# A change to a kernel

A Trainium2 kernel in raw Bass. Each change is traced through the code before it is run; then its result is given, and at the end why.

## The inputs

From the reference program:

~~~python
D_MODEL = 1024
BATCH = 1
SEQ = 256
DEPTH = 2
NSA_HEADS = 8
NSA_GROUPS = 2
NSA_HPG = NSA_HEADS // NSA_GROUPS
NSA_DK = 64
NSA_DV = 64
CMP_BLOCK = 32
CMP_STRIDE = 16
SLC_BLOCK = 64
N_SELECT = 16
WINDOW = 512
MLA_HEADS = 8
MLA_NOPE = 64
MLA_ROPE = 32
MLA_V = 64
MLA_Q_RANK = 384
MLA_KV_RANK = 256
ROPE_THETA = 10000.0
D_FF = 2816
N_MOD = 9
Q_BLOCK = 128
NORM_EPS = 1e-6
IN_SPLITS = (
    NSA_HEADS * NSA_DK,
    NSA_GROUPS * NSA_DK,
    NSA_GROUPS * NSA_DV,
    NSA_GROUPS * NSA_DK,
    NSA_GROUPS * NSA_DV,
    NSA_GROUPS * NSA_DK,
    NSA_GROUPS * NSA_DV,
    3 * NSA_HEADS,
    MLA_Q_RANK,
    MLA_KV_RANK,
    MLA_ROPE,
    2 * D_MODEL,
)
IN_TOTAL = sum(IN_SPLITS)
N_MIXERS = 2
N_A_LAYERS = (DEPTH + 1) // 2
N_B_LAYERS = DEPTH // 2
RMS_EPS = 1e-6
LRU_WIDTH = D_MODEL
LRU_HEADS = 4
LRU_BLOCK = LRU_WIDTH // LRU_HEADS
CONV_WIDTH = 4
LRU_C = 8.0
RWKV_HEAD = 64
RWKV_HEADS = D_MODEL // RWKV_HEAD
DECAY_LORA = 64
AAA_LORA = 64
GATE_LORA = 128
def setup_inputs(seed=0):
    out = dict(first_inputs(seed))
    for name, value in second_inputs(seed + 1).items():
        if name != "x":
            out[name + "_2"] = value
    return out
def setup_inputs(seed=0):
    import zlib
    import numpy as np
    out = dict(_drawn_inputs(seed))
    spreads = {}
    factors = {'cmpk_pe': 3.374,
     'mla_q_norm': 8.0,
     'mla_kv_norm': 5.332,
     'a_conv_b_2': 2.81,
     'a_gate_b_2': 8.0,
     'b_w1_2': 8.0,
     'b_w2_2': 8.0,
     'b_a0_2': 2.907,
     'b_a1_2': 2.999,
     'b_a2_2': 3.08,
     'b_gn_b_2': 33.685,
     'a_b_in_2': 3.126,
     'b_gn_g_2': 2.667}
    for name, (base, spread) in spreads.items():
        noise = np.random.default_rng([zlib.crc32(name.encode()), seed]).standard_normal(out[name].shape)
        drawn = base * np.exp(spread * noise) if base else spread * noise
        out[name] = __import__('jax').numpy.asarray(drawn.astype(out[name].dtype))
    for name, factor in factors.items():
        out[name] = (out[name] * factor).astype(out[name].dtype)
    return out
~~~

## The kernel

This version passes the check below. Parts that the changes do not touch are left out, as marked.

~~~python
import numpy as np
import concourse.bass as bass
from concourse import mybir
from contextlib import ExitStack
F32 = mybir.dt.float32
F32R = mybir.dt.float32r
ALU = mybir.AluOpType
ACT = mybir.ActivationFunctionType
AX = mybir.AxisListType
P = 128
D = 1024
S = 256
KD = D // P
QT = S // P
DEPTH = 2
DFF = 2816
KF = DFF // P
NMOD = 9
HEADS = 8
GROUPS = 2
HPG = HEADS // GROUPS
DK = 64
CMP_BLOCK, CMP_STRIDE = 32, 16
NCMP = S // CMP_STRIDE - CMP_BLOCK // CMP_STRIDE + 1
NOPE, ROPE = 64, 32
QH = NOPE + ROPE
# ... lines 27 to 29 left out
EPS = 1e-6
# ... lines 31 to 35 left out
RH, RN = 16, 64
# ... lines 37 to 40 left out
FF2 = 4 * D
KF2 = FF2 // P
GN_EPS = 64e-5
E_HALF = float(np.exp(-0.5))
# ... lines 45 to 51 stand in the diff
AHEAD = SPLITS - 1
def constant_columns():
# ... lines 54 to 58 left out
    half = ROPE // 2
# ... lines 60 to 89 left out
def packed(parts):
    at, n = {}, 0
    for k, w in parts:
        at[k] = (n, n + w)
        n += w
    return at, n
CONSTS = constant_columns()
ATTN = [k for k in CONSTS if k in ("cos", "sin") or k.startswith(("causal", "alibi", "cmp"))]
DELTA = ["before", "upto", "eye", "levels", "within"]
# ... lines 99 to 105 stand in the diff
            ("w0", KD), ("a0", KD), ("k_k", KD), ("k_a", KD), ("r_k", KD), ("gn_g", KD), ("gn_b", KD)]
VEC_AT, VEC_W = packed(VEC_COLS)
def bcast(x, n):
    return x.unsqueeze(len(x.shape)).broadcast_to((*x.shape, n))
# ... lines 110 to 112 left out
class Ledger:
# ... lines 114 to 117 left out
        self.taken = 0
    def sem(self, name):
        if name not in self.sems:
            self.sems[name] = self.ctx.enter_context(self.nc.semaphore(name))
        return self.sems[name]
    def did(self, name, key, also=(), by=1):
        kind = "bank_filled" if name.endswith("_raw") or name in FILLED else name
        self.counts[kind] = self.counts.get(kind, 0) + by
        for event in ((name, key), *also):
            assert event not in self.events, event
            self.events[event] = (kind, self.counts[kind], self.taken)
        return self.sem(kind), by
    def of(self, name, key):
        if self.seen is None:
            return self.sem("first_writing"), 1
        sem, count, taken = self.seen[(name, key)]
        if (name, key) in self.events:
            taken = self.events[(name, key)][2]
        if not self.fixed:
            self.taken = max(self.taken, taken)
        return self.sem(sem), count
def program(nc, dram, out, seen, stream):
    ctx = ExitStack()
    with ctx:
        led = Ledger(nc, ctx, seen)
        did, of = led.did, led.of
        order = []
        kinds, split_no = [], {}
        def ahead(taken):
            last, n, cut = None, max(taken - 1, 0), 0
# ... lines 148 to 154 stand in the diff
            return n
        def sb(name, shape, dtype=F32):
            return ctx.enter_context(nc.sbuf_tensor(name, shape, dtype))
# ... lines 158 to 160 left out
        ring = sb("weight_ring", [P, RING, CW])
        w_lo = nc.alloc_sbuf_tensor_at("weight_lower", [P, RING, CW], F32R, offset=ring_at)
        w_hi = sb("weight_upper", [P, SPLITS, CW], F32R)
        X = sb("x_t", [P, KD, S])
        xn = sb("xn_t", [P, KD, S])
        xn_hi = sb("xn_upper", [P, KD, S], F32R)
        free_at = next_place() - 4 * KD * S
        delta_consts = nc.alloc_sbuf_tensor_at("delta_consts", [P, DELTA_W], F32, offset=next_place())
        xn_hl = [xn_hi, sb("xn_lower", [P, KD, S], F32R)]
# ... lines 170 to 176 stand in the diff
        nmax = sb("nmax", [P, 2, HPG])
        den = sb("den", [P, 2, HPG])
        stat = sb("stat", [P, 4, QT * RH])
# ... lines 180 to 191 left out
        def parts(name, *starts, n=KD):
# ... lines 193 to 203 left out
        v_mla = tall(QT, HEADS * DK)
# ... lines 205 to 211 left out
        rope_tmp = take(2 * S)
# ... lines 213 to 219 stand in the diff
        qh = hid[:, MERGE:MERGE + HEADS, :]
# ... lines 221 to 275 left out
        def vec(name, i=0, n=1):
            a = VEC_AT[name][0]
            return vecs[:, a + i:a + i + n]
        def mods(l, seg, k, n=1):
# ... lines 280 to 283 left out
        ident, ones = const("ident"), const("ones")
# ... lines 285 to 294 left out
        PV_OF = {u: i for i, pv in enumerate(PV) for u in pv[3]}
        MERGES_FIRST = 4
        def merge_bank(m):
# ... lines 298 to 323 stand in the diff
                    sp.wait_ge(*of("weights_used", n - RING))
                sp.dma_start(ring[:, n % RING, 0:w], dram[name][i][:, 0:w]).then_inc(
                    led.sem(f"weights_in_{n % RING}"), 16)
            sp.wait_ge(*of("x_final", ((DEPTH - 1, 5), KD - 1)))
            sp.dma_start(out, X[:, :, :]).then_inc(*did("out_stored", 0, by=16))
            sp.wait_ge(*of("out_stored", 0))
        @block.tensor
        def _(pe):
            led.taken, led.fixed = 0, True
            readers = {}
            def refill(*banks):
                for b in banks:
                    for event in readers.pop(b, ()):
                        pe.wait_ge(*of(*event))
            def take_chunk(name, i, w, kind):
                order.append((name, i, w))
                kinds.append(kind)
                led.taken = len(order)
                return len(order) - 1
# ... lines 343 to 353 left out
            def arrived(name, i, w=CW):
                n = take_chunk(name, i, w, "whole")
                pe.wait_ge(led.sem(f"weights_in_{n % RING}"), 16 * (n // RING + 1))
                return ring[:, n % RING, 0:w], ("weights_used", n)
            def mm(o, w, r, first, last):
                return nc.tensor.matmul(o, w, r, start=first, stop=last)
            turn = [0]
            def next_bank(n=4):
                turn[0] += 1
# ... lines 363 to 401 stand in the diff
                pe.wait_ge(*of("squares", (n, k)))
# ... lines 403 to 420 left out
            def project(name, i, x, done, readers_of, b=None):
                w, *used = cut(name, i)
                b = next_bank() if b is None else b
                for k in range(KD):
                    mn = mm3(cols(b), w, k, [part[:, k, :] for part in x], k == 0, k == KD - 1)
# ... lines 426 to 433 stand in the diff
                        mn = mm3(cols(b), w, k, [part[:, k, :] for part in x], k == 0, k == KD - 1)
                        if k == KD - 1:
# ... lines 436 to 449 stand in the diff
                        if m % TILES == 0:
                            wc, *used = cut(name, i0 + m // TILES)
                        if f == 0 and hidden is not None:
# ... lines 453 to 458 left out
                        elif ends:
# ... lines 460 to 482 stand in the diff
                done = "in_raw"
                items = [("w_in", l * 29 + i, (done, (l, i)), [("latent", (l, i)), ("squares", (("m", l), i))])
# ... lines 485 to 491 stand in the diff
                        for i in range(a, b):
                            pe.wait_ge(*of("squares", (("m", l), i)))
                            mn = mm(bank[:, 4 + t, c:c + 1], wk[:, i, t * P:(t + 1) * P],
                                    ones[:, 0:1], i == a, i == b - 1)
# ... lines 496 to 501 stand in the diff
                for c in range(4):
                    mn = mm(cols(4, P, c * P), ones, diag[:, c, :], True, True)
                mn.then_inc(*did("rstd", ("m", l)))
                readers[4] = [("rstd_read", ("m", l))]
# ... lines 506 to 511 stand in the diff
                        for t, b in ((0, b0), (1, b1)):
                            mm(cols(b, TOKW - ROPE), xn[:, k, t * P:(t + 1) * P],
# ... lines 514 to 517 left out
                    mn.then_inc(*did("tok_raw", (l, c), also=[used]))
# ... lines 519 to 522 left out
                refill(6, 7)
                if l == 0:
                    pe.wait_ge(*of("w2_in", 0))
# ... lines 526 to 531 stand in the diff
                            for i in range(CMP_STRIDE):
                                mn = mm(bank[0:DK, 6 + g, v * CMP_STRIDE:v * CMP_STRIDE + NCMP],
# ... lines 534 to 536 left out
                        mn.then_inc(*did("cmp_raw", (l, v, c), also=[used]))
                readers[6] = [("cmp_hidden", (l, 0))]
# ... lines 539 to 544 stand in the diff
                    for e in range(2):
                        h = 2 * p2 + e
                        for k in range(KKV):
                            mn = mm(bank[0:DK, b, e * S:(e + 1) * S],
                                    w[:, k * 512 + h * DK:k * 512 + (h + 1) * DK],
                                    latent_n[:, KQ + k, :], k == 0, k == KKV - 1)
# ... lines 551 to 556 stand in the diff
                    for k in range(KKV):
                        mn = mm(cols(b, 512), latent_n[:, KQ + k, t * P:(t + 1) * P],
                                w[:, k * 512:(k + 1) * 512], k == 0, k == KKV - 1)
                    mn.then_inc(*did("uv_raw", (l, t), also=[used] if t == 1 else []))
# ... lines 561 to 575 left out
                for p2 in range(HEADS // 2):
                    b = next_bank()
                    for e in range(2):
                        for k in range(KQ):
                            if m % TILES == 0:
                                w, used = arrived("w_uq", l * 3 + m // TILES, TILES * QH)
# ... lines 582 to 595 left out
                mm(bank[rr, b, 0:S], const("rot")[rr, :], rope_k[rr, :], True, True).then_inc(
# ... lines 597 to 649 left out
                def unit_values(i):
# ... lines 651 to 660 left out
                    for j in range(HPG):
                        parts = []
# ... lines 663 to 697 left out
                for c in range(4):
                    for name, x, first in (("w_a", oa_hl, 0), ("w_b", ob_hl, 4)):
# ... lines 700 to 703 left out
                        for e in range(2):
                            f = 2 * c + e
                            b = next_bank()
                            for k in range(4):
                                j = e * 4 + k
                                mn = mm3(cols(b), w, j, [part[:, k, :] for part in x], k == 0, k == 3)
                            mn.then_inc(*did(name + "_raw", (l, f), also=used if e else []))
# ... lines 711 to 719 stand in the diff
                ffn(3 * l + 2, l, "ffn2", 3 * l + 2, 3 * l + 3)
# ... lines 721 to 726 left out
            def recurrent(i):
# ... lines 728 to 731 left out
                for g in range(2):
                    for h in range(LRU_HEADS):
                        for e in range(2):
# ... lines 735 to 744 left out
                            mn.then_inc(*did("lru_gate_raw", (g, f), also=used if f % 4 == 3 else []))
# ... lines 746 to 749 left out
            def mem_keys(i):
                for f in range(KD):
                    w, used = arrived("c_w_kv", i * KD + f)
# ... lines 753 to 757 left out
                    mn.then_inc(*did("mem_k_raw", (i, f), also=[used]))
                    readers[b] = [("mem_k", (i, f))]
                    held["mem_k_raw", (i, f)] = b
            def mem_values(i):
                for e in range(2):
                    bs = [2 * e, 2 * e + 1]
                    refill(*bs)
                    for k in range(KD):
                        if k % 2 == 0:
                            w, used = arrived("c_w_v", (i * 2 + e) * KD // 2 + k // 2)
# ... lines 768 to 770 left out
                        if k == KD - 1:
                            mn.then_inc(*did("mem_v_raw", (i, e), also=[used]))
                        elif k % 2:
                            mn.then_inc(*did("chunk_used", (i, "v", e, k), also=[used]))
# ... lines 775 to 847 left out
            def delta_mixer(i):
# ... lines 849 to 852 left out
                for j, wd in ((3, RN), (4, RN), (5, P)):
                    w, used = arrived("lora1", j - 3, KD * wd)
# ... lines 855 to 862 left out
                    w, used = arrived("lora2", j - 3)
# ... lines 864 to 882 left out
            def delta_core():
# ... lines 884 to 892 left out
                for n in range(4):
                    q, b = n // 2, 4 * (1 - n % 2)
                    refill(*range(b, b + 4))
                    for j in range(4):
                        k = 4 * (n % 2) + j
                        for m, src in enumerate((bt, kt_)):
                            for e in range(2):
                                ts = slice(q * P + e * CH, q * P + (e + 1) * CH)
                                for p in range(2):
                                    at = j % 2 * S + m * P
# ... lines 903 to 907 left out
                def in_pairs(b, lhs, rhs, q, done, w=CH):
                    n = 512 // w
                    half = RH // 2
# ... lines 911 to 1012 left out
                def through(c, lhs, rhs, b, done):
# ... lines 1014 to 1019 left out
                    mn.then_inc(*did(done, c))
# ... lines 1021 to 1038 left out
            for i in range(DEPTH):
# ... lines 1040 to 1050 left out
                if i + 1 < DEPTH:
                    squares_of_two((i + 1, 0))
        @block.vector
# ... lines 1054 to 1060 stand in the diff
                    worked[0] = n + 1
                    if kinds[n] == "cut":
                        j = split_no[n]
                        dve.wait_ge(*of("weight_upper", j))
                        V.tensor_tensor(w_lo[:, n % RING, :], ring[:, n % RING, :],
                                        w_hi[:, j % SPLITS, :].bitcast(F32), ALU.subtract).then_inc(
# ... lines 1067 to 1102 stand in the diff
                    last = V.tensor_scalar(root[:, 0, t:t + 1], bank[:, 4 + t, 0:1], 1.0 / cnt, EPS,
                                           ALU.mult, ALU.add)
                    last.then_inc(*did("mean", (n, t), also=[("mean_square", n)] if t else []))
# ... lines 1106 to 1110 left out
                                    ALU.mult).then_inc(*did("diag", (n, t), also=[("rstd_diag", n)] if t else []))
# ... lines 1112 to 1117 stand in the diff
                            *did(event, (n, k), also=[("rstd_read", n)] if k == KD - 1 else []))
                    if k >= LAG and event == "scaled":
                        lower(xn_hl, k - LAG, xn[:, k - LAG, :], ("normed_upper", (n, k - LAG)),
                              ("normed_lower", (n, k - LAG)))
            def squares_add(n, k):
# ... lines 1123 to 1126 left out
                V.tensor_tensor(src[:, 0, :], src[:, 0, :], src[:, k, :], ALU.add).then_inc(
                    *did("squares_added", (n, k)))
            def residual(s, gain, n):
                for f in range(KD):
                    dve.wait_ge(*due("down_raw", (s, f)))
                    b = held["down_raw", (s, f)]
                    V.scalar_tensor_tensor(X[:, f, :], cols(b), gain(f), X[:, f, :], ALU.mult,
                                           ALU.add).then_inc(*did("residual", (s, f)))
                    if f >= 2:
                        squares_add(n, f - 1)
            def ffn(s, l, which, norm):
# ... lines 1138 to 1147 left out
            def mix(l, s, norm):
# ... lines 1149 to 1151 left out
                for v in range(2):
                    dve.wait_ge(*due("kv", (l, v)))
                    x = kv_t[:, v, :].rearrange("p (n i) -> p i n", i=CMP_STRIDE)
                    for c in range(2):
                        a = c * CMP_STRIDE
                        pe_ = vec("pe", (l * 2 + v) * CMP_BLOCK + a, CMP_STRIDE)
                        V.tensor_tensor(blocks_pe[:, v, a:a + CMP_STRIDE, :], x[:, :, c:c + NCMP],
                                        bcast(pe_, NCMP), ALU.add).then_inc(
# ... lines 1160 to 1162 left out
                for t in range(QT):
                    for c, cnt in enumerate((QRANK, KVRANK)):
                        last = V.tensor_scalar(root[:, 0, 2 * c + t:2 * c + t + 1],
                                               bank[:, 4 + t, c:c + 1], 1.0 / cnt, EPS, ALU.mult, ALU.add)
                        last.then_inc(*did("mean", (n, t, c), also=[("mean_square", n)] if t + c == 2 else []))
# ... lines 1168 to 1182 left out
                V.tensor_scalar(gates[:, :, :], gates[:, :, :], 1.0, None, ALU.add).then_inc(*did("gate_den", l))
# ... lines 1184 to 1272 left out
                for c in range(4):
                    for name in ("w_a", "w_b"):
                        for e in range(2):
# ... lines 1276 to 1284 left out
                            else:
# ... lines 1286 to 1288 left out
                                V.tensor_tensor(xn[:, f, :], xn[:, f, :], silu[:, e, :], ALU.add).then_inc(
                                    *did("merged", (s, f)))
                                if f:
                                    lower(xn_hl, f - 1, xn[:, f - 1, :], ("merged_upper", (s, f - 1)),
# ... lines 1293 to 1319 stand in the diff
                dve.wait_ge(*due("rstd", n))
# ... lines 1321 to 1328 left out
            def added(n, gain, event="x_added"):
# ... lines 1330 to 1334 left out
                for k in range(KD):
                    dve.wait_ge(*due("mixed_n", (n, k)))
                    V.tensor_tensor(X[:, k, :], X[:, k, :], t_out[:, k, :], ALU.add).then_inc(
# ... lines 1338 to 1341 left out
            def step(ins, also=()):
# ... lines 1343 to 1420 left out
            def delta_mixer(i):
# ... lines 1422 to 1489 left out
                def used(name, m, out_t, src, op):
# ... lines 1491 to 1517 left out
            def delta_core():
# ... lines 1519 to 1527 left out
                    V.tensor_tensor(of_heads(lak, n), ps[:, 1, 0], mask("before"), ALU.mult).then_inc(
                        *did("mats_part", (n, 0)))
# ... lines 1530 to 1574 left out
                for c in (1, 2):
# ... lines 1576 to 1578 left out
                    at = lambda x: x.rearrange("p (b k) t -> p b k t", b=2)
# ... lines 1580 to 1584 left out
                    V.tensor_tensor(state[:, c + 1], state[:, c + 1], gain_w[:, c], ALU.add).then_inc(
                        *did("state", c + 1))
                    if c == 1:
                        ts = slice(3 * CH, 4 * CH)
                        dve.wait_ge(*due("y_read_raw", 3))
                        V.tensor_tensor(y_read[:, :, ts], chunk_bank(7), ar[:, 1, :, ts], ALU.add).then_inc(
                            *did("y_read", 3))
                for c in range(1, NCH):
# ... lines 1593 to 1598 left out
                    V.tensor_tensor(x, ps, x, ALU.add).then_inc(
# ... lines 1600 to 1634 left out
            work_ahead(len(kinds))
        @block.scalar
# ... lines 1637 to 1643 stand in the diff
                    worked[0] = n + 1
                    if kinds[n] == "cut":
                        j = split_no[n]
                        act.wait_ge(led.sem(f"weights_in_{n % RING}"), 16 * (n // RING + 1))
                        if j >= SPLITS:
                            act.wait_ge(*of("cut_used", j - SPLITS))
                        A.activation(w_hi[:, j % SPLITS, :], ring[:, n % RING, :], ACT.Copy).then_inc(
                            *did("weight_upper", j))
# ... lines 1652 to 1658 stand in the diff
                A.activation(dst[0][:, k, :], src, ACT.Copy).then_inc(*did(*done))
            def squares(n, ready):
                for k in range(KD):
                    if ready is not None:
                        act.wait_ge(*due(*ready(k)))
                    A.activation(sq[:, k, :], X[:, k, :], ACT.Square).then_inc(*did("squares", (n, k)))
            def root_of(n, w=2):
                act.wait_ge(*due("mean_square", n))
                A.activation(root[:, 1, 0:w], root[:, 0, 0:w], ACT.Sqrt).then_inc(*did("root", n))
            def shift(n, sh):
                for k in range(KD):
                    act.wait_ge(*due("scaled", (n, k)))
                    A.activation(xn[:, k, :], xn[:, k, :], ACT.Identity, bias=sh(k)).then_inc(
                        *did("normed", (n, k)))
                    upper(xn_hl, k, xn[:, k, :], ("normed", (n, k)), ("normed_upper", (n, k)))
            def ffn(s):
                for f in range(KF + 1):
                    if f < KF:
# ... lines 1677 to 1679 left out
                        A.activation(silu[:, f % 2, :], cols(held["gate_raw", (s, f)]), ACT.Silu).then_inc(
# ... lines 1681 to 1684 left out
            def mix(l, s):
# ... lines 1686 to 1770 left out
                for f in range(KD):
# ... lines 1772 to 1782 stand in the diff
                    shift(n, lambda k: mods(l, 3 * s3, k))
                    if n == 0:
                        act.dma_start(attn_consts, dram["attn_consts"]).then_inc(
                            *did("attn_consts_in", 0, by=16))
                        act.dma_start(w2[:, :, :], dram["w2"]).then_inc(*did("w2_in", 0, by=16))
# ... lines 1788 to 1793 left out
            def squares2(n, src, ready):
                for k in range(KD):
                    if ready is not None:
                        act.wait_ge(*due(*ready(k)))
                    A.activation(t_sq[:, k, :], src[:, k, :], ACT.Square).then_inc(*did("squares", (n, k)))
            def evac(raw, key, dst, done, func=ACT.Copy, ps=None, **more):
                act.wait_ge(*due(raw, key))
                A.activation(dst, cols(held[raw, key]) if ps is None else ps, func, **more).then_inc(
# ... lines 1802 to 1959 left out
            act.dma_start(slot[10], dram["mem"]).then_inc(*did("mem_in", 0, by=16))
# ... lines 1961 to 1985 left out
            work_ahead(len(kinds))
        @block.gpsimd
        def _(pool):
# ... lines 1989 to 2007 stand in the diff
                    w = 1 if p2 < 0 else 2
                    pool.wait_ge(*of("rot_raw", (l, p2)))
                    x = rope_k[rr, :].rearrange("p (h t) -> p h t", h=1) if p2 < 0 else qh[rr, 2 * p2:2 * p2 + 2, :]
                    G.tensor_tensor(x, x, bcast_mid(const("cos")[rr, :], w), ALU.mult).then_inc(
                        *did("rope_cos", (l, p2)))
                    if p2 == 0:
                        pool.wait_ge(*of("rope_k", l))
                        G.tensor_copy(kh[rr, :, :], bcast_mid(rope_k[rr, :], HEADS)).then_inc(*did("k_mla", l))
                for u in range(NU):
                    kind, g, q = UNITS[u]
                    w = width(kind, q)
# ... lines 2019 to 2025 stand in the diff
                    G.tensor_tensor(kt_, kt_, k_t, ALU.mult).then_inc(*did("k_scaled", 0))
                    for n in range(4):
                        pool.wait_ge(*of("lab", n))
                    for n in range(LEVELS):
                        for q in range(QT):
# ... lines 2031 to 2034 left out
                            G.tensor_tensor(mi[:, q], lab[:, q], bcast_mid(lv, RH), ALU.mult).then_inc(
                                *did("level", (n, q)))
                for q in range(QT):
                    pool.wait_ge(*of("mem_rden", (i, q)))
                    G.tensor_tensor(sc2[:, q], sc2[:, q], bcast(den[:, q, :], S), ALU.mult).then_inc(
                        *did("mem_probs", (i, q)))
    return led.events, order
def tiles(w):
    k, f = w.shape
    t = w.reshape(k // P, P, f // P, P).transpose(2, 0, 1, 3)
    return np.ascontiguousarray(t.reshape(-1, TILES, P, P).transpose(0, 2, 1, 3)).reshape(-1, P, CW)
def columns(v):
    return v.reshape(-1, P).T
def laid_out(x):
    a = {k: np.asarray(v) for k, v in x.items()}
    L = range(DEPTH)
    cut = np.cumsum([0, 512, 128, 128, 128, 128, 128, 128, 24, QRANK, KVRANK, ROPE, 2 * D])
# ... lines 2052 to 2055 left out
    d["x"] = a["x"][0].T.reshape(KD, P, S).transpose(1, 0, 2)
    d["consts"] = np.concatenate([CONSTS[k] for k in CONSTS if k not in ATTN + DELTA], 1)
    d["delta_consts"] = np.concatenate([CONSTS[k] for k in DELTA], 1)
# ... lines 2059 to 2065 stand in the diff
             "mem_norm_2", "a_conv_w_2", "a_conv_b_2", "a_b_in_2", "a_gate_b_2", "a_lambda_2",
             "a_b_out_2", "b_mu_2", "b_w0_2", "b_a0_2", "b_k_k_2", "b_k_a_2", "b_r_k_2",
# ... lines 2068 to 2074 stand in the diff
    d["w_in"] = each(lambda l: tiles(np.concatenate(
        [w[l][:, cq], w[l][:, ckv], w[l][:, kc], w[l][:, vc], w[l][:, ks], w[l][:, kw],
# ... lines 2077 to 2108 left out
def build(scrap, nc, shapes):
    seen, stream = None, []
    for target in (*scrap, nc):
        dram = {k: target.dram_tensor(k + "_dram", s, F32, kind="ExternalInput").ap()
# ... lines 2113 to 2125 left out
~~~

## The check

Each version is built for the chip and then run in the instruction-level simulator with its race detector on. The run must end, and the outputs must be finite and agree with the reference within bounds. A version can fail by a data race, a semaphore race, a deadlock, NaN or inf, wrong values, a read of memory that it has not written, or a refusal by the build. The simulator fills memory that was never written with NaN and refuses most reads of bytes that still belong to an earlier tile.

## Change 1, to the kernel above

~~~diff
--- before.py
+++ after.py
@@ -45,7 +45,7 @@
 HEAP = 112 * 256
 TILES = 8
 CW = TILES * P
-RING = 9
+RING = 8
 SPLITS = 4
 FIRST = 3
 LAG = 2
@@ -99,7 +99,7 @@
 CONST_AT, CONST_W = packed([(k, v.shape[1]) for k, v in CONSTS.items() if k not in ATTN + DELTA])
 ATTN_AT, ATTN_W = packed([(k, CONSTS[k].shape[1]) for k in ATTN])
 DELTA_AT, DELTA_W = packed([(k, CONSTS[k].shape[1]) for k in DELTA])
-VEC_COLS = [("b_ada", DEPTH * NMOD * KD), ("c", KD), ("final_norm", KD),
+VEC_COLS = [("b_ada", DEPTH * NMOD * KD), ("final_norm", KD),
             ("mla_q_norm", DEPTH * KQ), ("mla_kv_norm", DEPTH * KKV), ("pe", DEPTH * 2 * CMP_BLOCK),
             ("ln", DEPTH * 6 * KD), ("mem_norm", KD), ("conv_w", CONV * KD), ("conv_b", KD),
             ("b_in", 2 * KD), ("gate_b", 2 * KD), ("lam", KD), ("b_out", KD), ("mu", 6 * KD),
@@ -148,7 +148,7 @@
             while n < len(kinds):
                 if n >= taken and (cut == AHEAD or last is not None and n - last >= RING):
                     break
-                if last is None and kinds[n] != "ada":
+                if last is None:
                     last = n
                 cut += n >= taken and kinds[n] == "cut"
                 n += 1
@@ -170,7 +170,7 @@
         consts = sb("consts", [P, CONST_W])
         vecs = sb("vecs", [P, VEC_W])
         mod = sb("mod", [P, DEPTH * NMOD * KD])
-        c_act = sb("c_act", [P, KD])
+        c_rows = sb("c_rows", [P, D])
         silu = sb("silu", [P, 2, S])
         root = sb("root", [P, 4, 4])
         diag = sb("diag", [P, 4, P])
@@ -213,7 +213,6 @@
         rope_k = take(S)
         attn_consts = take(ATTN_W)
         bank = ctx.enter_context(nc.psum_tensor("banks", [P, 8, 512], F32))
-        ada_part = v_mla[:, :, :].rearrange("p a (b c) -> p (a b) c", c=P)
         hid = arena.rearrange("p (k t) -> p k t", t=S)
         hid_hl = parts("hidden", 0, KF * S, n=KF)
         gm = hid[:, 0:MERGE, :]
@@ -298,26 +297,16 @@
             return 4 + m if m < MERGES_FIRST else 7 - PV_OF[m - MERGES_FIRST] % 2
         def width(kind, q):
             return NCMP if kind == "cmp" else (q + 1) * P
-        ADA = [(0, i) for i in range(NMOD * KD)] + [(1, i) for i in range(NMOD * KD)]
-        ADA_PARTS = [(a * KD, b * KD, bk) for a, b, bk in (
-            (0, 2, 6), (2, 3, 7), (3, 8, 6), (8, 9, 7), (9, 12, 6), (12, 18, 7))]
-        ADA_AT = {0: (1, 2), 2: (3, 4), 3: (5,)}
-        FFN_STEPS = KF + KD - 2
-        def ada_chunks(s, step):
-            if s not in ADA_AT:
-                return []
-            a, b = ADA_PARTS[ADA_AT[s][0]][0], ADA_PARTS[ADA_AT[s][-1]][1]
-            at = [min(a + (b - a) * n // FFN_STEPS, b) for n in (step, step + 1)]
-            return [(i, part) for i in range(*at) for part in ADA_AT[s]
-                    if ADA_PARTS[part][0] <= i < ADA_PARTS[part][1]]
+        ADA_AT = {0: (2, 3, 4), 1: (5, 6, 7), 2: (8, 9, 10), 3: (11, 12, 13), 4: (14, 15, 16), 5: (17,)}
+        ADA_STEPS = {0: KF + 4, 1: 23, 2: KF + 4, 3: KF + 4, 4: 23, 5: KF}
+        ADA_FIRST = [seg * KD + k for k in range(KD) for seg in (1, 0)]
         slot_of = {}
-        beside = [i for i in range(2 * NMOD * KD) if i >= ADA_PARTS[0][1] or i % 2]
-        beside_no = {i: n for n, i in enumerate(beside)}
         held = {}
         block = ctx.enter_context(nc.Block())
         @block.sync
         def _(sp):
             led.taken = 0
+            sp.dma_start(c_rows[:, :], dram["c_rows"]).then_inc(*did("c_in", 0, by=16))
             sp.dma_start(vecs[:, :], dram["vecs"]).then_inc(*did("vecs_in", 0, by=16))
             for n, (name, i, w) in enumerate(stream):
                 if n >= RING:
@@ -363,39 +352,14 @@
                 b = (turn[0] - 1) % n
                 refill(b)
                 return b
-            def ada_first():
-                a, b, bk = ADA_PARTS[0]
-                pe.wait_ge(*of("c_act", 0))
-                for i in range(a, b + 1):
-                    if i < b and i not in beside_no:
-                        w, used = arrived("w_ada", i)
-                        for k in range(KD):
-                            mn = mm(bank[:, bk, i - a:i - a + 1], w[:, k * P:(k + 1) * P],
-                                    c_act[:, k:k + 1], k == 0, k == KD - 1)
-                        mn.then_inc(*did("ada_raw", i, also=[used]))
-                    elif i < b:
-                        slot_of[i] = take_chunk("w_ada", i, CW, "ada")
-                    if i == 2:
-                        pe.wait_ge(*of("consts_in", 0))
-                    if i - 3 in beside_no or i == b:
-                        for n in [i - 3] if i < b else [i - 3, i - 1]:
-                            ada_column(n, a, bk)
-                readers[bk] = [("mod_sum", 0)]
-            def ada_column(i, a, bk):
-                pe.wait_ge(*of("ada_part", i))
-                mm(bank[:, bk, i - a:i - a + 1], ada_part[:, beside_no[i] % 8, :], ones[:, 0:1], True, True
-                   ).then_inc(*did("ada_raw", i))
-            def ada_take(s, step):
-                for i, _ in ada_chunks(s, step):
+            def ada_take(chunks):
+                for i in chunks:
                     slot_of[i] = take_chunk("w_ada", i, CW, "ada")
-            def ada_sum(s, step):
-                for i, part in ada_chunks(s, step):
-                    a, b, bk = ADA_PARTS[part]
-                    if i == a:
-                        refill(bk)
-                    ada_column(i, a, bk)
-                    if i == b - 1:
-                        readers[bk] = [("mod_sum", part)]
+            def ada_step(s, step):
+                n = ADA_STEPS.get(s, 0)
+                if step < n:
+                    chunks = [seg * KD + k for seg in ADA_AT[s] for k in range(KD)]
+                    ada_take(chunks[len(chunks) * step // n:len(chunks) * (step + 1) // n])
             def squares_sum(n, k, kn, tts=range(QT)):
                 if k == 0:
                     refill(4, 5)
@@ -426,8 +390,9 @@
                 mn.then_inc(*did(*done, also=used))
                 readers[b] = readers_of
                 held[done] = b
-            def project_first(items, x, ready):
+            def project_first(items, x, ready, after=()):
                 took = [(*cut(name, i), next_bank(), done, readers_of) for name, i, done, readers_of in items]
+                ada_take(after)
                 for k in range(KD):
                     pe.wait_ge(*of(ready[0], (ready[1], k)))
                     for w, *used, b, done, readers_of in took:
@@ -436,14 +401,15 @@
                             mn.then_inc(*did(*done, also=used))
                             readers[b] = readers_of
                             held[done] = b
-            def project_all(items, x, ready):
+            def project_all(items, x, ready, ada=None):
                 project_first(items[:FIRST], x, ready)
-                for name, i, done, readers_of in items[FIRST:]:
+                for n, (name, i, done, readers_of) in enumerate(items[FIRST:]):
+                    ada_step(ada, n)
                     project(name, i, x, done, readers_of)
             def down(name, i0, x, kt, hidden, s, norm, reader="residual", ffn=None):
                 wc = None
                 for f in range(KD):
-                    ada_take(ffn, KF + f)
+                    ada_step(ffn, KF + f)
                     b = next_bank()
                     for k in range(kt):
                         m = f * kt + k
@@ -460,23 +426,19 @@
                             mn.then_inc(*did("chunk_used", (s, m), also=ends))
                     readers[b] = [(reader, (s, f))]
                     held["down_raw", (s, f)] = b
-                    ada_sum(ffn, KF + f - 1)
-                ada_sum(ffn, KF + KD - 1)
                 squares_of_two(norm)
             def ffn(s, l, which, norm, next_norm):
                 spread(norm)
                 def items(f):
                     return [(which + "_gate", l * KF + f, ("gate_raw", (s, f)), [("silu", (s, f))]),
                             (which + "_up", l * KF + f, ("up_raw", (s, f)), [("hidden", (s, f))])]
-                ada_take(s, 0)
-                ada_take(s, 1)
-                project_first(items(0) + items(1)[0:1], xn_hl, ("normed_lower", norm))
+                project_first(items(0) + items(1)[0:1], xn_hl, ("normed_lower", norm),
+                              ADA_FIRST[KD + 4:] if s == 0 else ())
+                ada_step(s, 0)
                 for f in range(1, KF):
-                    if f > 1:
-                        ada_take(s, f)
+                    ada_step(s, f)
                     for name, i, done, readers_of in items(f)[f == 1:]:
                         project(name, i, xn_hl, done, readers_of)
-                    ada_sum(s, f - 1)
                 down(which + "_down", l * KF, hid_hl, KF, "hidden_lower", s, next_norm, ffn=s)
             def mix(l, s, norm, next_norm):
                 spread(norm)
@@ -485,7 +447,7 @@
                          for i in range(KQ + KKV)]
                 items += [("w_in", l * 29 + 5 + i, (done, (l, 5 + i)), [("kv" if i < 2 else "kv_attn", (l, i))])
                           for i in range(4)]
-                project_all(items, xn_hl, ("normed_lower", norm))
+                project_all(items, xn_hl, ("normed_lower", norm), s)
                 refill(4, 5)
                 for t in range(QT):
                     for c, (a, b) in enumerate(((0, KQ), (KQ, KQ + KKV))):
@@ -496,6 +458,7 @@
                 mn.then_inc(*did("square_sums", ("m", l)))
                 readers[4] = readers[5] = [("mean_square", ("m", l))]
                 for i in range(4):
+                    ada_step(s, 6 + i)
                     project("w_in", l * 29 + 9 + i, xn_hl, (done, (l, 9 + i)), [("q", (l, i))])
                 refill(4)
                 pe.wait_ge(*of("rstd_diag", ("m", l)))
@@ -506,6 +469,7 @@
                 b0, b1, b2 = next_bank(), next_bank(), next_bank()
                 at = 0
                 for c, n in enumerate((3, 3, 2)):
+                    ada_step(s, 10 + c)
                     w, used = arrived("w_tok", l * 3 + c, n * TOKW)
                     for k in range(at, at + n):
                         wk_ = w[:, (k - at) * TOKW:(k - at + 1) * TOKW]
@@ -526,6 +490,8 @@
                 for v in range(2):
                     pe.wait_ge(*of("blocks_pe", (l, v)))
                     for c in range(2):
+                        ada_step(s, 13 + 4 * v + 2 * c)
+                        ada_step(s, 14 + 4 * v + 2 * c)
                         w, used = arrived("cmp_w1", (l * 2 + v) * 2 + c)
                         for g in range(GROUPS):
                             r = slice(DK * g, DK * g + DK)
@@ -539,6 +505,7 @@
                 readers[7] = [("cmp_hidden", (l, 1))]
                 for k in range(KKV):
                     pe.wait_ge(*of("latent_n", (l, KQ + k)))
+                ada_step(s, 21)
                 w, used = arrived("w_uk", l)
                 for p2 in range(HEADS // 2):
                     b = next_bank()
@@ -551,6 +518,7 @@
                     mn.then_inc(*did("uk_raw", (l, p2), also=[used] if p2 == 3 else []))
                     readers[b] = [("k_nope", (l, p2))]
                     held["uk_raw", (l, p2)] = b
+                ada_step(s, 22)
                 w, used = arrived("w_uv", l)
                 for t in range(QT):
                     b = next_bank()
@@ -711,9 +679,10 @@
                             readers[b] = [(name + "_gated", (l, f))]
                             held[name + "_raw", (l, f)] = b
                 down("w_out", l * KD, xn_hl, KD, "merged_lower", s, next_norm)
-            ada_first()
+            pe.wait_ge(*of("consts_in", 0))
             for k in range(KD):
                 squares_sum(0, k, KD)
+            ada_take(ADA_FIRST[:KD + 4])
             for l in range(DEPTH):
                 ffn(3 * l, l, "ffn1", 3 * l, 3 * l + 1)
                 mix(l, 3 * l + 1, 3 * l + 1, 3 * l + 2)
@@ -1054,7 +1023,7 @@
         def _(dve):
             led.taken, led.fixed = 0, False
             V = nc.vector
-            worked = [0]
+            worked, starting = [0], [True]
             def work_ahead(upto):
                 led.fixed = True
                 for n in range(worked[0], upto):
@@ -1067,36 +1036,36 @@
                             *did("weight_lower", j))
                     elif kinds[n] == "ada":
                         i = order[n][1]
-                        dve.wait_ge(*of("ada_product", i))
-                        m = beside_no[i]
-                        if m >= 8:
-                            dve.wait_ge(*of("ada_raw", beside[m - 8]))
-                        w = ring[:, n % RING, :].rearrange("p (k c) -> p c k", k=KD)
-                        V.tensor_reduce(ada_part[:, m % 8, :], w, AX.X, ALU.add).then_inc(
-                            *did("ada_part", i, also=[("weights_used", n)]))
+                        half = 0.5 if i // KD % NMOD in (2, 8) else 1.0
+                        if n == 0:
+                            dve.wait_ge(*of("c_act", 0))
+                            dve.wait_ge(*of("bias_half", 0))
+                        dve.wait_ge(led.sem(f"weights_in_{n % RING}"), 16 * (n // RING + 1))
+                        w = ring[:, n % RING, :]
+                        V.tensor_tensor_reduce(w, w, c_rows[:, :], half, vec("b_ada", i), ALU.mult, ALU.add,
+                                               mod[:, i:i + 1]).then_inc(
+                            *did("ada_mod", i, also=[("weights_used", n)]))
                 led.fixed = False
             def due(name, key):
                 event = of(name, key)
-                work_ahead(ahead(led.taken))
+                if not starting[0]:
+                    work_ahead(ahead(led.taken))
                 return event
+            def modulated(*chunks):
+                for i in chunks:
+                    work_ahead(slot_of[i] + 1)
+                    dve.wait_ge(*of("ada_mod", i))
             def lower(dst, k, src, upper, done, also=()):
                 dve.wait_ge(*due(*upper))
                 V.tensor_tensor(dst[1][:, k, :], src, dst[0][:, k, :].bitcast(F32), ALU.subtract
                                 ).then_inc(*did(*done, also=also))
-            def mod_sum(part):
-                a, b, bk = ADA_PARTS[part]
-                dve.wait_ge(*due("ada_raw", b - 1))
-                if part == 0:
-                    dve.wait_ge(*due("vecs_in", 0))
-                V.tensor_tensor(mod[:, a:b], bank[:, bk, 0:b - a], vec("b_ada", a, b - a),
-                                ALU.add).then_inc(*did("mod_sum", part))
-                dve.wait_ge(*due("mod_sum", part))
-                segs = [i for i in range(a // KD, b // KD) if i % NMOD % 3 == 1 or i % NMOD in (2, 8)]
-                for seg in segs:
-                    m = mod[:, seg * KD:(seg + 1) * KD]
-                    one = seg % NMOD % 3 == 1
-                    V.tensor_scalar(m, m, 1.0 if one else 0.5, None, ALU.add if one else ALU.mult).then_inc(
-                        *did("mod_step", seg, also=[("mod", part)] if seg == segs[-1] else []))
+            def bias_steps():
+                dve.wait_ge(*due("vecs_in", 0))
+                b = vec("b_ada", 0, DEPTH * NMOD * KD).rearrange("p (l s k) -> p l s k", l=DEPTH, k=KD)
+                V.tensor_scalar(b[:, :, 1::3, :], b[:, :, 1::3, :], 1.0, None, ALU.add).then_inc(
+                    *did("bias_one", 0))
+                V.tensor_scalar(b[:, :, 2::6, :], b[:, :, 2::6, :], 0.5, None, ALU.mult).then_inc(
+                    *did("bias_half", 0))
             def rstd(n, cnt=D):
                 dve.wait_ge(*due("square_sums", n))
                 for t in range(QT):
@@ -1112,6 +1081,8 @@
             def normalise(n, out_t, gain, event, ready=None):
                 dve.wait_ge(*due("rstd", n))
                 for k in range(KD + LAG):
+                    if n == 0 and k < KD:
+                        modulated(KD + k, k)
                     if k < KD:
                         V.scalar_tensor_tensor(out_t[:, k, :], X[:, k, :], gain(k), cols(4), ALU.mult,
                                                ALU.mult).then_inc(
@@ -1293,27 +1264,23 @@
                                           ("merged_lower", (s, f - 1)))
                 lower(xn_hl, KD - 1, xn[:, KD - 1, :], ("merged_upper", (s, KD - 1)),
                       ("merged_lower", (s, KD - 1)))
-            mod_sum(0)
+            bias_steps()
             rstd(0)
             for l in range(DEPTH):
                 for s3 in range(3):
                     n = 3 * l + s3
-                    if n == 0:
-                        dve.wait_ge(*due("mod", 0))
+                    seg = (l * NMOD + 3 * s3) * KD
+                    if n:
+                        modulated(*range(seg, seg + 2 * KD))
                     normalise(n, xn, lambda k: mods(l, 3 * s3 + 1, k), "scaled")
+                    starting[0] = False
                     if s3 == 1:
                         mix(l, n, n)
                     else:
                         ffn(n, l, "", n)
-                    parts = ADA_AT.get(n, ())
-                    if len(parts) == 2:
-                        mod_sum(parts[0])
-                        dve.wait_ge(*due("mod", parts[0]))
+                    modulated(*range(seg + 2 * KD, seg + 3 * KD))
                     residual(n, lambda f: mods(l, 3 * s3 + 2, f), n + 1)
                     rstd(n + 1)
-                    for part in parts[-1:]:
-                        mod_sum(part)
-                        dve.wait_ge(*due("mod", part))
             normalise(6, X, lambda k: vec("final_norm", k), "x_second")
             rstd("mem")
             def gained(n, src, dst, gain, parts):
@@ -1637,7 +1604,7 @@
         def _(act):
             led.taken = 0
             A = nc.scalar
-            worked = [0]
+            worked, starting = [0], [True]
             def work_ahead(upto):
                 led.fixed = True
                 for n in range(worked[0], upto):
@@ -1652,7 +1619,8 @@
                 led.fixed = False
             def due(name, key):
                 event = of(name, key)
-                work_ahead(ahead(led.taken))
+                if not starting[0]:
+                    work_ahead(ahead(led.taken))
                 return event
             def upper(dst, k, src, ready, done):
                 act.wait_ge(*due(*ready))
@@ -1772,11 +1740,12 @@
                     upper(xn_hl, f, xn[:, f, :], ("merged", (s, f)), ("merged_upper", (s, f)))
             act.dma_start(X[:, :, :], dram["x"]).then_inc(*did("x_in", 0, by=16))
             act.dma_start(consts[:, :], dram["consts"]).then_inc(*did("consts_in", 0, by=16))
-            act.wait_ge(*due("vecs_in", 0))
-            A.activation(c_act[:, :], vec("c", 0, KD), ACT.Silu).then_inc(*did("c_act", 0))
+            act.wait_ge(*due("c_in", 0))
+            A.activation(c_rows[:, :], c_rows[:, :], ACT.Silu).then_inc(*did("c_act", 0))
             act.wait_ge(*due("x_in", 0))
             squares(0, None)
             root_of(0)
+            starting[0] = False
             for l in range(DEPTH):
                 for s3 in range(3):
                     n = 3 * l + s3
@@ -1989,19 +1958,7 @@
             led.taken = 0
             G = nc.gpsimd
             rr = slice(NOPE, QH)
-            def ada_products(chunks):
-                for i in chunks:
-                    n = slot_of[i]
-                    pool.wait_ge(led.sem(f"weights_in_{n % RING}"), 16 * (n // RING + 1))
-                    w = ring[:, n % RING, :].rearrange("p (k c) -> p k c", k=KD)
-                    G.tensor_tensor(w, w, bcast(c_act[:, :], P), ALU.mult).then_inc(
-                        *did("ada_product", i))
-            def ada_of(s):
-                return [i for step in range(KF + KD) for i, _ in ada_chunks(s, step)]
-            pool.wait_ge(*of("c_act", 0))
-            ada_products([i for i in beside if i < ADA_PARTS[0][1]])
             for l in range(DEPTH):
-                ada_products(ada_of(3 * l))
                 if l == 0:
                     pool.wait_ge(*of("attn_consts_in", 0))
                 for p2 in range(-1, HEADS // 2):
@@ -2019,7 +1976,6 @@
                     pool.wait_ge(*of("prob_scale", (l, u)))
                     s_ = scores[:, u % 2, :, 0:w]
                     G.tensor_tensor(s_, s_, bcast(den[:, u % 2, :], w), ALU.mult).then_inc(*did("probs", (l, u)))
-                ada_products(ada_of(3 * l + 2))
             for i in range(DEPTH):
                 if i == 1:
                     pool.wait_ge(*of("b_scaled", 0))
@@ -2059,7 +2015,7 @@
     d["attn_consts"] = np.concatenate([CONSTS[k] for k in ATTN], 1)
     pe = np.stack([np.concatenate([a[n][l].T] * 2, 0) for l in L for n in ("cmpk_pe", "cmpv_pe")], 1)
     d["vecs"] = np.concatenate(
-        [columns(a["b_ada"].reshape(-1)), columns(a["c"][0]), columns(a["final_norm"]),
+        [columns(a["b_ada"].reshape(-1)), columns(a["final_norm"]),
          columns(a["mla_q_norm"].reshape(-1)), columns(a["mla_kv_norm"].reshape(-1)),
          pe.reshape(P, -1), columns(a["ln_gains_2"].reshape(-1)),
          *(columns(a[n].reshape(-1)) for n in (
@@ -2068,7 +2024,8 @@
              "b_gn_g_2", "b_gn_b_2"))], 1)
     d["w2"] = np.stack([a[n][l] for l in L for n in ("cmpk_w2", "cmpv_w2")], 1)
     each = lambda f: np.concatenate([f(l) for l in L])
-    d["w_ada"] = each(lambda l: tiles(a["w_ada"][l]))
+    d["w_ada"] = each(lambda l: a["w_ada"][l].T.reshape(-1, P, D))
+    d["c_rows"] = np.repeat(a["c"], P, 0)
     for n in ("ffn1_gate", "ffn1_up", "ffn1_down", "ffn2_gate", "ffn2_up", "ffn2_down", "w_out"):
         d[n] = each(lambda l: tiles(a[n][l]))
     w = a["w_in"]
~~~

### Trace

1. The hunks, in order.
- `RING` 9→8: ring slots, `w_lo` (aliased on the ring), the `weights_in_*` semaphores.
- `VEC_COLS` and `laid_out` lose `c`; `c_rows` [128,1024] becomes an input.
- `ahead`: `last` is now set on any kind, "ada" included.
- `c_act` becomes `c_rows`; `ada_part` goes.
- The `ADA_*` tables are rewritten; `sp` loads `c_rows`.
- PE: the ada matmuls go, `ada_take`/`ada_step` only reserve chunks; `project_first` gets `after`.
- DVE: each ada chunk is one `tensor_tensor_reduce` into `mod`; `bias_steps`, `modulated` and the `starting` flag are new.
- ACT: the `starting` flag, and Silu on `c_rows`.
- Pool: `ada_products` removed.
- `w_ada` is laid out transposed.

2. Space. The ring loses 1024·4 = 4096 bytes per partition and `c_rows` adds 4096. `c_act` (32 bytes) and the `c` columns (32 bytes) go. Nothing grows.

3. Does the new arithmetic give the same `mod`? `a["w_ada"][l].T.reshape(-1, P, D)` gives chunk i, partition p = output column i·128+p, with all 1024 inputs along the free axis. `c_rows` repeats c on 128 rows. The sum of half·w·c plus the bias lands in `mod[:, i]`. Bias segments `1::3` = 1,4,7 get +1 and `2::6` = 2,8 are halved, matching `half` for `(2, 8)`. The products agree in shape and value with the reference form, taking the op's scale and initial value as their argument positions suggest.

4. Is every chunk reserved before use? `ADA_FIRST` = [8,0,9,1,…,15,7], 16 entries; 12 come from `ada_take(ADA_FIRST[:KD + 4])` and 4 from `after`. For s=0, 26 steps: 0..21 in `ffn`, 22..25 in `down`. For s=1, 23 steps: n = 0..5, 6..9, 10..12, 13..20, 21, 22. For s=5, 22 steps. Segments 2..17 are all covered, and `mix` calls `down` with `ffn=None`, which yields 0 steps.

5. Who writes `c_rows` and the bias before the first read? `sp` fills `c_rows` ("c_in"), ACT waits on it and writes Silu in place ("c_act"), and DVE at `n == 0` waits "c_act" and "bias_half". Chunk 0 is the first ada chunk, since `squares_sum` takes none. "bias_one" has no wait of its own; "bias_half" comes later in the same DVE queue, which the Trainium skill's PSUM page calls strict FIFO. Whether the detector accepts that order is a small open risk.

6. Stream order at the start. Chunks 0..11 are ada: 0→8, 1→0, 2→9, 3→1, 4→10, 5→2, 6→11, 7→3, and so on. `project_first` then takes its three items through `cut`, chunks 12, 13 and 14 (the body of `cut` is left out; its kind is evidently "cut"), then `after` gives ada chunks 15..18. `sp` issues DMA n only after `of("weights_used", n - RING)`. With RING = 8, chunk 12 needs chunk 4 used, 13 needs 5, 14 needs 6.

7. DVE in `normalise(0, …)`. At k=0 `modulated(8, 0)` works chunks 0,1; at k=1 chunks 2,3; at k=2 chunks 4,5. After `scaled (0,2)`, `k >= LAG` holds with LAG = 2, so `lower(xn_hl, 0, …)` emits a wait on `normed_upper (0,0)`. Can `due` there first work chunk 6? `if not starting[0]` closes that: `starting[0] = False` for DVE stands after `normalise` returns. DVE thus stands at that wait with chunks 0..5 used. Chunk 6 comes only from `modulated(11, 3)` at k=3.

8. ACT before `normed_upper (0,0)`. ACT clears `starting` before its loop. `shift` begins with `act.wait_ge(*due("scaled", (0, 0)))`, and `due` emits the work ahead before the wait. What is `led.taken`? DVE recorded `scaled` after `due("rstd", 0)`. That PE event comes from `spread(norm)` in `ffn` (its body is left out), called after `ada_take` of 12 chunks and before `project_first`, so PE's `led.taken` is 12. DVE takes 12, as it is not fixed there, and `scaled (0,0)` carries 12 to ACT.

9. `ahead(12)` by hand: n starts at 11, `last` = 11. At n=12 `cut` is 0, becoming 1; at n=13 it becomes 2; at n=14 it becomes 3; at n=15 `cut == AHEAD` (SPLITS−1 = 3) breaks. The distance limit 15−11 = 4 is under 8. It returns 15. ACT therefore emits, before its wait for `scaled (0,0)`, the upper halves of chunks 12, 13 and 14, each behind `act.wait_ge(led.sem(f"weights_in_{n % RING}"), 16 * (n // RING + 1))`. For chunk 14 that is `weights_in_6` ≥ 32. `j >= SPLITS` is false for j = 0,1,2.

10. Does the wait for chunk 14 close? `weights_in_6` reaches 16 with chunk 6 and 32 with chunk 14. `sp` holds DMA 14 for `weights_used 6`, the seventh "ada_mod" increment. DVE has made six and waits for `normed_upper (0,0)`. ACT makes that only after the Identity for k=0, which stands behind the wait on `weights_in_6`. The cycle is: DVE waits on ACT, ACT on the DMA, `sp` on DVE.

11. Is there another way out? PE does not release chunk 6, because the only "weights_used" event for an ada chunk is in DVE's `also=[("weights_used", n)]`. Pool no longer touches ada chunks. With nine slots, DMA 14 would need chunk 5, which DVE finishes at k=2 before its wait; the eight-slot ring is what closes the cycle. The order within each queue is fixed, so no timing avoids it.

12. Remaining places, briefly. In-place `w` in the reduce has identical input and output patterns with two tensor inputs, so no second half runs ahead. All SBUF operands start at partition 0. Banks 6 and 7 lose their ada readers together with the writers. The later `modulated` calls come after this stop.

13. Weighing. The bias order is a possible fault only. The three-way wait in the first normalisation is met on every schedule; its weakest link is the left-out `spread`, from which `rstd` taking 12 is inferred. The forecast is a hang at the start, with DVE having used six ada chunks, ACT on `weights_in_6`, and `sp` on the seventh ada increment.

Verdict before the run: it deadlocks (chance of passing: 10 in 100).

### Result

The version deadlocked.

~~~text
DeadlockException: Deadlock detected!
simulate(): machine quiescent with 20 timeline(s) still parked — deadlock:
  core 0 I-1663: parked on SemWait { wait: SyncWait { sync_type: semaphore, id: 118, ant_name: Some("weight_lower"), wait_mode: sem_ge_imm, wait_value: Some(1), wait_reg: None }, receive_overhead_ns: 12 }
  core 0 I-21108: parked on SemWait { wait: SyncWait { sync_type: semaphore, id: 203, ant_name: Some("normed_upper"), wait_mode: sem_ge_imm, wait_value: Some(1), wait_reg: None }, receive_overhead_ns: 7 }
  core 0 I-25913: parked on SemWait { wait: SyncWait { sync_type: semaphore, id: 108, ant_name: Some("weights_in_6"), wait_mode: sem_ge_imm, wait_value: Some(32), wait_reg: None }, receive_overhead_ns: 8 }
[cut]
~~~

## Trying a fix

Steps 9 and 10 found it: `weights_in_6` at 32 is ACT's early wait for chunk 14, `normed_upper` at 1 is DVE's wait, and `weight_lower` at 1 is PE's. The fault is the place where ACT clears `starting`: `normed_upper (0,0)` must come first.

~~~diff
--- before.py
+++ after.py
@@ -1640,4 +1640,5 @@
                         *did("normed", (n, k)))
                     upper(xn_hl, k, xn[:, k, :], ("normed", (n, k)), ("normed_upper", (n, k)))
+                    starting[0] = False
             def ffn(s):
                 for f in range(KF + 1):
@@ -1746,5 +1747,4 @@
             squares(0, None)
             root_of(0)
-            starting[0] = False
             for l in range(DEPTH):
                 for s3 in range(3):
~~~

ACT now makes `normed_upper (0,0)` before cutting chunks 12 to 14. DVE passes its first `lower`, uses chunk 6 at k=3, and DMA 14 may start. Clearing the flag only after the whole `shift` would fail: at k=6 `modulated` reaches chunk 15 through those cuts, before `scaled (0,6)`. No space or count changes. Left are the argument order of `tensor_tensor_reduce`, the separate "bias_one" semaphore, and later waits on the eight-slot ring. Chance of passing: 77 in 100.

The patched version passed the check.

The run confirms the place for ACT and that the forecast's remaining doubts do no harm in the simulator; on a chip the patched version was not run. The patch cures the fault. It gives up only ACT's early cutting of chunks 12 to 14 before its first `scaled` wait; clearing the flag after a later k, up to k = 5, would also do by the code. That `weight_lower` is PE's wait rests on the left-out body of `cut`.

## Why change 1 failed

An engine may emit a work-ahead wait for a load only if the chunk that frees its slot is used without a result which that engine makes after the wait. The rule is the code's own wait order: `sp` holds load n for `weights_used` of n − RING.

In the passing kernel DVE waited for `mod` part 0, all 16 columns, before `normalise`, so no ada work lay between its `scaled` steps.

A chip would likely hang as well: queues are in order and these semaphores are real (not run).

The trace in hindsight. The forecast before the change's run was right and reached the real cause. Steps 7 to 10 decided it, and they hold when recounted: six chunks used after k = 2, `ahead(12)` = 15, chunk 14 on slot 6, its load behind chunk 6.

Step 8 rested on the left-out `spread`; the printed wait for chunk 14 confirms that ACT worked that far ahead. Step 11's nine-slot remark follows from 14 − 9 = 5 (not run).

The "bias_one" doubt of step 5 and the argument order guessed in step 3 stand unchanged in the patched version, which passed, so in the simulator both are harmless.

To carry over. When a ring loses a slot, or chunks move to an engine that also waits on a second engine, take each work-ahead wait emitted before that second engine's next result and check that the chunk freeing its slot is used before the first engine waits for that result.
